# A change to a kernel

A Trainium2 kernel in raw Bass. Each change is traced through the code before it is run; then its result is given, and at the end why.

## The inputs

From the reference program:

~~~python
D_MODEL = 2048
BATCH = 1
SEQ = 256
DEPTH = 2
GDN_HEADS = 16
GDN_HEAD_DIM = 128
GDN_WIDTH = GDN_HEADS * GDN_HEAD_DIM
GDN_CHUNK = 64
CONV_K = 4
CONV_CH = 3 * GDN_WIDTH
SWA_Q_HEADS = 32
SWA_KV_HEADS = 4
SWA_HEAD_DIM = 64
SWA_GROUP = SWA_Q_HEADS // SWA_KV_HEADS
SWA_WIDTH = SWA_Q_HEADS * SWA_HEAD_DIM
SWA_KV_WIDTH = SWA_KV_HEADS * SWA_HEAD_DIM
WINDOW = 128
SWA_BLOCK = 128
ROPE_THETA = 10000.0
NORM_EPS = 1e-6
L2_EPS = 1e-6
SPLIT_SIZES = (CONV_CH, GDN_HEADS, GDN_HEADS, GDN_WIDTH,
               SWA_WIDTH, SWA_KV_WIDTH, SWA_KV_WIDTH, SWA_WIDTH,
               D_MODEL, D_MODEL)
IN_COLS = CONV_CH + 2 * GDN_HEADS + GDN_WIDTH + 2 * SWA_WIDTH + 2 * SWA_KV_WIDTH + 2 * D_MODEL
DEPTH_2 = 1
GRID_W = 64
D_ATTN = D_MODEL // 2
HEAD_DIM = 128
N_ATTN_HEADS = D_ATTN // HEAD_DIM
WIN_R = 8
WIN_C = 16
D_REC = D_MODEL - D_ATTN
REC_BLOCKS = 8
REC_BLOCK_W = D_REC // REC_BLOCKS
CONV_W = 4
C_RG = 8.0
D_IN_PROJ = 3 * D_ATTN + 2 * D_REC
D_PLE = 256
def setup_inputs(seed=0):
    out = dict(first_inputs(seed))
    for name, value in second_inputs(seed + 1).items():
        if name != "x":
            out[name + "_2"] = value
    return out
def setup_inputs(seed=0):
    import zlib
    import numpy as np
    out = dict(_drawn_inputs(seed))
    spreads = {}
    factors = {'norm_w': 3.577,
     'gdn_norm_w': 4.21,
     'swa_sinks': 8.0,
     'g_mix_pre_2': 2.748,
     'rpb_2': 8.0,
     'b_rg_a_2': 60.222,
     'b_rg_i_2': 30.931,
     'g_attn_out_2': 17.029,
     'g_rec_out_2': 16.956,
     'g_mix_post_2': 3.901,
     'g_ffn_pre_2': 3.738,
     'g_ffn_post_2': 18.267,
     'g_ple_pre_2': 32.152,
     'g_ple_post_2': 25.147,
     'conv_b_2': 4.267}
    for name, (base, spread) in spreads.items():
        noise = np.random.default_rng([zlib.crc32(name.encode()), seed]).standard_normal(out[name].shape)
        drawn = base * np.exp(spread * noise) if base else spread * noise
        out[name] = __import__('jax').numpy.asarray(drawn.astype(out[name].dtype))
    for name, factor in factors.items():
        out[name] = (out[name] * factor).astype(out[name].dtype)
    return out
~~~

## The kernel

This version passes the check below. Parts that the changes do not touch are left out, as marked.

~~~python
import itertools
from contextlib import ExitStack
import numpy as np
import concourse.bass as bass
from concourse import mybir
F32 = mybir.dt.float32
F32R = mybir.dt.float32r
I32 = mybir.dt.int32
ALU = mybir.AluOpType
ACT = mybir.ActivationFunctionType
AX = mybir.AxisListType
P = 128
D = 2048
KT = D // P
T = 256
# ... lines 16 to 60 left out
    def start(self, who):
        self.seen[who] = []
        if who == "act":
            self.seen["dma"] = []
    def done(self, inst, who, step):
        seen = self.seen.setdefault(who, [])
        assert step not in seen, (self.stage, who, step)
        seen.append(step)
        known = self.places.setdefault(who, [])
        if step not in known:
            known.append(step)
        assert known.index(step) == len(seen) - 1, (self.stage, who, step)
        inst.then_inc(self.sem(who), 16 if who == "dma" else 1)
# ... lines 74 to 79 left out
    def wait(self, eng, who, step, run=0):
        known = self.places.get(who, [])
        at = known.index(step) + 1 if step in known else 1
        unit = 16 if who == "dma" else 1
        eng.wait_ge(self.sem(who), (run * len(known) + at) * unit + (1 if who in self.seeded else 0))
def build_program(nc, places, x_t, c_t, pos, stream, ada, ple_w, ple_x, rg_w, rpb, consts, params, params2, out_t, until=None):
    ctx = ExitStack()
    with ctx:
        def sb(name, shape, dt=F32):
            return ctx.enter_context(nc.sbuf_tensor(name, shape, dt))
# ... lines 90 to 92 left out
        Y = sb("Y", [P, KT, T])
        H = sb("H", [P, KT, 2, T], F32R)
        O = sb("O", [P, KT, 2, T], F32R)
        Hh, Hl, Oh, Ol = H[:, :, 0, :], H[:, :, 1, :], O[:, :, 0, :], O[:, :, 1, :]
# ... lines 97 to 102 left out
        WS = sb("WS", [P, 7168])
# ... lines 104 to 112 left out
        PB = [ctx.enter_context(nc.psum_tensor(f"bank{i}", [P, 512], F32)) for i in range(8)]
        G = PB[0:2]
# ... lines 115 to 140 left out
        half_used = sem("half_used")
        tile_ready = sem("tile_ready")
        tile_taken = sem("tile_taken")
# ... lines 144 to 167 left out
        st_end = [stage("end_a", seeded=("dve",)), stage("end_b", seeded=("dve",))]
# ... lines 169 to 201 left out
        def pe_half(pe, q, sbk, k, fill, bank, xh, xl, between=None, tiles=None, each=None):
            out = G[bank]
            pe.wait_ge(lo_ready, q * 8 + (2 * sbk + k + 1))
            if k == 0:
                pe.wait_ge(tile_taken, fill + 1)
            s = (2 * sbk + k) % 4
            for j in range(KT // 2):
                if j == KT // 4 and between:
                    between()
                kt = k * (KT // 2) + j
                if tiles and kt % 4 == 0:
                    tiles(kt // 4)
                if each:
                    each(kt)
                wh, wl = Wh[:, s, j * P:(j + 1) * P], Wl[:, s, j * P:(j + 1) * P]
                first, last = kt == 0, kt == KT - 1
                pe.matmul(out[:, 0:T], wh, xh[:, kt, :], start=first, stop=False)
                pe.matmul(out[:, 0:T], wh, xl[:, kt, :], start=False, stop=False)
                mm = pe.matmul(out[:, 0:T], wl, xh[:, kt, :], start=False, stop=last)
            mm.then_inc(half_used, 1)
        def pe_wide(pe, q, sbk, k, fill, bank, x, tiles=None):
            out = G[bank]
            pe.wait_ge(lo_ready, q * 8 + (2 * sbk + k + 1))
            if k == 0:
                pe.wait_ge(tile_taken, fill + 1)
            s = (2 * sbk + k) % 4
            for j in range(KT // 2):
                kt = k * (KT // 2) + j
                if tiles and kt % 4 == 0:
                    tiles(kt // 4)
                wh, wl = Wh[:, s, j * P:(j + 1) * P], Wl[:, s, j * P:(j + 1) * P]
                pe.matmul(out[:, :], wh, x[:, kt, :, :], start=kt == 0, stop=False)
                mm = pe.matmul(out[:, 0:T], wl, x[:, kt, 0, :], start=False, stop=kt == KT - 1)
            mm.then_inc(half_used, 1)
        def pe_pair(pe, q, fill, x, wide, each, part=(0, KT // 2)):
            if part[0] == 0:
                pe.wait_ge(lo_ready, q * 8 + 3)
                pe.wait_ge(tile_taken, fill + 1)
            for c in range(*part):
                for b in range(2):
                    if c == 0 and b:
                        pe.wait_ge(tile_taken, fill + 2)
                    if c == KT // 4 and b:
                        pe.wait_ge(lo_ready, q * 8 + 4)
                    for kt in (2 * c, 2 * c + 1):
                        if b == 0:
                            each(kt)
                        j, s, out = kt % (KT // 2), 2 * b + kt // (KT // 2), G[b]
                        wh, wl = Wh[:, s, j * P:(j + 1) * P], Wl[:, s, j * P:(j + 1) * P]
                        first, last = kt == 0, kt == KT - 1
                        if wide:
                            pe.matmul(out[:, :], wh, x[:, kt, :, :], start=first, stop=False)
                        else:
                            pe.matmul(out[:, 0:T], wh, x[:, kt, 0, :], start=first, stop=False)
                            pe.matmul(out[:, 0:T], wh, x[:, kt, 1, :], start=False, stop=False)
                        mm = pe.matmul(out[:, 0:T], wl, x[:, kt, 0, :], start=False, stop=last)
                        if b == 0 and kt in (KT // 2 - 1, KT - 1):
                            mm.then_inc(half_used, 1)
            if part[1] == KT // 2:
                mm.then_inc(half_used, 2)
# ... lines 262 to 264 left out
        def dve_tile(dve, q, sbk, fill, bank, dst):
            dve.wait_ge(half_used, q * 8 + (2 * sbk + 2))
            dve.wait_ge(tile_taken, fill + 2)
            return dve.tensor_reduce(dst, G[bank][:, :].rearrange("p (x t) -> p t x", x=2), AX.X, ALU.add).then_inc(tile_taken, 1)
        def act_cast(act, q, sbk, k):
            n = 2 * sbk + 4 + k
            act.wait_ge(landed[(sbk + 2) % 4], (q + ((sbk + 2) // 4 + 1)) * 16)
            act.wait_ge(half_used, q * 8 + (n - 3))
# ... lines 273 to 278 left out
        def act_tile(act, q, sbk):
            act.wait_ge(half_used, q * 8 + (2 * sbk + 2))
        block = ctx.enter_context(nc.Block())
        @block.sync
        def _(sp):
# ... lines 284 to 287 left out
            sp.dma_start(Y[:, 0:1, :].bitcast(I32), pos).then_inc(const_in, 16)
# ... lines 289 to 372 left out
        def act_mod_norm(act, l):
# ... lines 374 to 376 left out
            for j in range(KT):
                S.wait(act, "dve", f"a{j}", l)
                S.done(act.activation(Hh[:, j, :], Y[:, j, :], ACT.Identity, bias=MOD[:, j:j + 1]), "act", f"hi{j}")
        def dve_mod_norm(dve, l):
# ... lines 381 to 384 left out
            def low(j):
                S.wait(dve, "act", f"hi{j}", l)
                S.done(dve.scalar_tensor_tensor(Hl[:, j, :], Y[:, j, :], MOD[:, j:j + 1], Hh[:, j, :].bitcast(F32), ALU.add, ALU.subtract), "dve", f"lo{j}")
            for j in range(KT):
                S.done(dve.scalar_tensor_tensor(Y[:, j, :], X[:, j, :], NW[:, j:j + 1], RS[:, 0, :], ALU.mult, ALU.mult), "dve", f"a{j}")
# ... lines 390 to 395 left out
        def act_square(act, S, j, w):
            if j > 3:
                S.wait(act, "dve", f"acc{max(j - 4, 1)}")
            S.done(act.activation(SQ[:, j % 4, :], Y[:, j, :], ACT.Square), "act", f"sq{j}")
            S.wait(act, "act", f"sq{j}")
            S.done(act.activation(Y[:, j, :], Y[:, j, :], ACT.Identity, scale=w[:, j:j + 1], bias=const("zero")), "act", f"w{j}")
# ... lines 402 to 415 left out
        def act_rstd(act, S, src, to, count, name, wait=None):
# ... lines 417 to 419 left out
            S.done(act.activation(RS[:, to, :], src, ACT.Ln, bias=const("eps"), scale=1.0 / count), "act", f"ln_{name}")
            S.wait(act, "act", f"ln_{name}")
            S.done(act.activation(RS[:, to, :], RS[:, to, :], ACT.Exp, scale=-0.5, bias=const("zero")), "act", name)
        def dve_post(dve, S):
            S.wait(dve, "act", "rstd")
            def scaled(g):
                S.done(dve.tensor_tensor(Y[:, 4 * g:4 * g + 4, :], Y[:, 4 * g:4 * g + 4, :], RS[:, 0:1, :].to_broadcast([P, 4, T]), ALU.mult), "dve", f"t{g}")
            def added(g):
                S.wait(dve, "dve", f"t{g}")
                S.done(dve.tensor_tensor(X[:, 4 * g:4 * g + 4, :], X[:, 4 * g:4 * g + 4, :], Y[:, 4 * g:4 * g + 4, :], ALU.add), "dve", f"x{g}")
# ... lines 430 to 435 left out
        def act_raw_high(act, S, post, w, squares):
            def square(g):
                S.done(act.activation(squares[:, 4 * g:4 * g + 4, :], X[:, 4 * g:4 * g + 4, :], ACT.Square), "act", f"sq{g}")
            for n, (a, b) in enumerate(LATE_GROUPS):
                post.wait(act, "dve", f"x{a}")
                for j in range(a, b):
                    S.done(act.activation(Hh[:, j, :], X[:, j, :], ACT.Identity, scale=w[:, j:j + 1], bias=const("zero")), "act", f"hi{j}")
# ... lines 443 to 459 left out
        def dve_post_low(dve, post, S, w):
            S.start("dve")
            post.wait(dve, "act", "rstd")
            def scaled(n):
                a, b = LATE_GROUPS[n]
                post.done(dve.tensor_tensor(Y[:, a:b, :], Y[:, a:b, :], RS[:, 0:1, :].to_broadcast([P, b - a, T]), ALU.mult), "dve", f"t{a}")
            def added(n):
                a, b = LATE_GROUPS[n]
                post.wait(dve, "dve", f"t{a}")
                post.done(dve.tensor_tensor(X[:, a:b, :], X[:, a:b, :], Y[:, a:b, :], ALU.add), "dve", f"x{a}")
            def low(a, b):
                for j in range(a, b):
                    S.wait(dve, "act", f"hi{j}")
                    S.done(dve.scalar_tensor_tensor(Hl[:, j, :], X[:, j, :], w[:, j:j + 1], Hh[:, j, :].bitcast(F32), ALU.mult, ALU.subtract), "dve", f"lo{j}")
# ... lines 474 to 492 left out
        def act_high(act, S, w, first, last):
            for j in range(first, last):
                S.wait(act, "dve", f"t{group_of(j, first)}")
                S.done(act.activation(Hh[:, j, :], Y[:, j, :], ACT.Identity, scale=w[:, j:j + 1], bias=const("zero")), "act", f"hi{j}")
        def dve_scaled(dve, S, src, rs, first, last):
            j = first
            while j < last:
                n = 2 if j < first + 4 else 4
                yield range(j, j + n), S.done(dve.tensor_tensor(Y[:, j:j + n, :], src[:, j:j + n, :], rs.to_broadcast([P, n, T]), ALU.mult), "dve", f"t{j}")
                j += n
        def dve_lower(dve, S, w, j, high="act"):
            S.wait(dve, high, f"hi{j}")
            S.done(dve.scalar_tensor_tensor(Hl[:, j, :], Y[:, j, :], w[:, j:j + 1], Hh[:, j, :].bitcast(F32), ALU.mult, ALU.subtract), "dve", f"lo{j}")
# ... lines 506 to 518 left out
        def act_setup(act):
# ... lines 520 to 522 left out
            S.done(act.activation(NW[:], CA[:], ACT.Tanh, scale=0.5), "act", "tanh_c")
# ... lines 524 to 526 left out
        def dve_setup(dve):
# ... lines 528 to 530 left out
            S.done(dve.tensor_copy(rx[:, 0, :], Y[:, 0, :].bitcast(I32)), "dve", "pos")
# ... lines 532 to 665 left out
        def dve_gate(dve, l):
            st_gm.start("dve")
            st_gm.wait(dve, "pe", "sums", l)
            st_gm.done(dve.tensor_tensor(MOD[:, 32:48], B[1][:, 0:16], PAR[:, l, bass.ds(PAR_AT["ada_b"][0] + 32, 16)], ALU.add), "dve", "gate")
            st_gm.wait(dve, "dve", "gate", l)
# ... lines 671 to 676 left out
        few = O[:, 14:16, :, :].rearrange("p a b c -> p (a b c)").rearrange("p (k c) -> p k c", c=4 * HEADS)
        pick = [SEC_X[0:4 * HEADS, 32 + x * HEADS:32 + (x + 1) * HEADS] for x in range(2)]
        def pe_pre(pe, l):
            S, q, f = st_pre, l * Q_LAYER, l * TILES
            S.start("pe")
            pe_pair(pe, q, f, H, False, mod_normed(pe, l))
            S.wait(pe, "dve", "few_low", l)
            for kt in range(KT):
                i = pe.matmul(B[4][0:4 * HEADS, :], few[:, kt, :], H[:, kt, :, :], start=kt == 0, stop=kt == KT - 1)
# ... lines 686 to 691 left out
            for b in range(2, 4):
                for k in range(2):
                    pe_half(pe, q, b, k, f + b, b % 2, Hh, Hl)
# ... lines 695 to 711 left out
        def act_pre(act, l):
# ... lines 713 to 716 left out
            for b in range(4):
# ... lines 718 to 720 left out
                if b == 2:
                    S.wait(act, "pe", "picked", l)
                    S.done(act.activation(ba[:, 0, :], B[5][0:HEADS, 0:T], ACT.Identity, scale=-1.0, bias=const("zero")[0:HEADS]), "act", "beta")
# ... lines 724 to 728 left out
                    S.done(act.activation(ba_abs, ba_abs, ACT.Exp, scale=-1.0), "act", "exp_b")
# ... lines 730 to 733 left out
                act_tile(act, q, b)
                if b == 0:
                    act.wait_ge(tile_taken, f + 2)
                act.copy((vt[:, b, :] if b < 2 else kx[:, b - 2, :]), G[b % 2][:, 0:T]).then_inc(tile_taken, 1)
# ... lines 738 to 777 left out
        def dve_keys(dve, l):
# ... lines 779 to 784 left out
            for h in range(2):
                half = slice(64 * h, 64 * h + 64)
                for to in range(2):
                    S.done(dve.tensor_tensor(KR[64 * to:64 * to + 64, h::2, :], kc[half], ks[half], ALU.add), "dve", f"k_rot{h}{to}")
# ... lines 789 to 794 left out
        def tok(a, c, half=None):
            if half is not None:
                return TOK[:, a, :].rearrange("p (c h t) -> p c h t", h=2, t=2)[:, bass.ds(c, 1), :, half].rearrange("p c h -> p (c h)").unsqueeze(2).to_broadcast([P, 2, P])
# ... lines 798 to 814 left out
        def pe_gdn(pe, l, i, fresh, chain):
# ... lines 816 to 920 left out
            for n in range(16):
# ... lines 922 to 924 left out
                pe_half(pe, q + b // 4, b % 4, k, l * TILES + 4 + i * 8 + b, b % 2, Hh, Hl, between=lambda: between(n))
        def act_gdn(act, l, i, fresh, chain):
# ... lines 927 to 934 left out
            def work(n):
                if n == 0:
                    S.done(act.activation(zs, zin, ACT.Tanh, scale=0.5), "act", "tanh_z")
# ... lines 938 to 961 left out
                if n == SCAN + 4:
                    act_table(act, LN_EXP)
                    S.wait(act, "pe", "ossq", r)
                    S.done(act.activation(osq, B[4][:, :].rearrange("p (a b) -> p a b", b=T), ACT.Ln, scale=1.0 / P, bias=const("eps")), "act", "o_ln")
                    S.wait(act, "act", "o_ln", r)
                    S.done(act.activation(osq, osq, ACT.Exp, scale=-0.5, bias=const("zero")), "act", "o_rs")
                if n == SCAN + 6:
                    S.wait(act, "dve", "o_out", r)
                    S.done(act.copy(Oh[:, bass.ds(c * 2, 2), :], ot), "act", "o_hi")
            def front(n):
# ... lines 972 to 975 left out
                if n == (SCAN + 2 if chain else SCAN + 1):
                    F.wait(act, "dve", "conv3_3", f)
                    F.done(act.activation(tm2, cs2, ACT.Tanh, scale=0.5), "act", "tanh")
# ... lines 979 to 981 left out
                if n == (SCAN + 5 if chain else SCAN + 4):
# ... lines 983 to 987 left out
                    for h in range(2):
                        F.wait(act, "act", f"ln{h}", f)
                        F.done(act.activation(tm2[:, 2 * h:2 * h + 2, :], tm2[:, 2 * h:2 * h + 2, :], ACT.Exp, scale=-0.5,
                                              bias=const("zero" if h else "lnq")), "act", f"rs{h}")
                    F.wait(act, "pool", "E2", f)
                    F.done(act.activation(E[:, :, :], E[:, :, :], ACT.Exp, scale=-1.0), "act", "decay")
                if n == (SCAN + 6 if chain else SCAN + 5):
                    F.wait(act, "dve", "conv5_3", f)
                    F.done(act.activation(tv, cs[:, 4:6, :], ACT.Tanh, scale=0.5), "act", "tanh_v")
            for n in range(16):
# ... lines 998 to 1003 left out
                if k and fresh:
                    if chain and b == 6:
                        S.wait(act, "dve", "zs", r)
                    act_tile(act, q + b // 4, b % 4)
                    dst = cin[:, b, 3:3 + T] if b < 6 else zin[:, b - 6, :]
                    act.copy(dst, G[b % 2][:, 0:T]).then_inc(tile_taken, 1)
                elif k:
                    if b == 0:
                        F.wait(act, "dve", "qkn", r)
                    act_tile(act, q + b // 4, b % 4)
                    act.activation(gates8[:, b, :], G[b % 2][:, 0:T], ACT.Tanh, scale=0.5).then_inc(tile_taken, 1)
# ... lines 1015 to 1048 left out
        def dve_gdn(dve, l, i, fresh, chain):
# ... lines 1050 to 1068 left out
            def before(n):
# ... lines 1070 to 1073 left out
                elif LEVEL <= n < LEVEL + PACKED:
# ... lines 1075 to 1090 left out
            def after(n):
# ... lines 1092 to 1101 left out
                if n == 1:
                    for m in range(2):
                        S.wait(dve, "pe", "k_tok", r)
                        half = slice(1 - m, 4, 2)
                        S.done(dve.tensor_tensor(u4(tok3[:, m, :])[:, half, :], u4(B[2][:, :])[:, half, :], tok((2, 4)[m], c, 1 - m), ALU.mult), "dve", f"kt{m}")
                if LEVEL <= n < LEVEL + PACKED:
# ... lines 1108 to 1115 left out
                    elif s == 16:
# ... lines 1117 to 1141 left out
                if n == SCAN + 7:
                    S.wait(dve, "act", "o_hi", r)
                    S.done(dve.tensor_tensor(Ol[:, bass.ds(c * 2, 2), :], ot, Oh[:, bass.ds(c * 2, 2), :].bitcast(F32), ALU.subtract), "dve", "o_lo")
# ... lines 1145 to 1165 left out
                if n == (SCAN + 7 if chain else SCAN + 5):
                    F.wait(dve, "act", "tanh_v", f)
                    F.done(dve.scalar_tensor_tensor(cs[:, 4:6, :], tv, 1.0, cs[:, 4:6, :], ALU.add, ALU.mult), "dve", "silu_v")
            for n in range(16):
                if chain:
                    before(n)
                if n or not chain:
                    late = 1 if chain else 0
                    dve_low(dve, q + (n - late) // 8, (n - late) // 2 % 4, (n - late) % 2)
                if chain:
                    after(n)
                if fresh:
                    front(n)
# ... lines 1179 to 1184 stand in the diff
            q, f = end_at(l, half)
            def ready(kt):
                if half == 0 and kt == KT - 2:
                    st_gdn.wait(pe, "dve", "o_lo", l * PAIRS + PAIRS - 1)
                if half and kt in (4, 10):
# ... lines 1190 to 1211 stand in the diff
                st_swa.wait(act, "dve", "lo3", l * KV + KV - 1)
                st_y.start("act")
            slabs(act, l, -1)
            for b in range(24):
                if half and b == 23:
# ... lines 1217 to 1231 stand in the diff
        def dve_y(dve, l, g):
            st_y.wait(dve, "act", f"hi{g}", l)
            st_y.done(dve.tensor_tensor(Hl[:, 4 * g:4 * g + 4, :], Y[:, 4 * g:4 * g + 4, :],
                                        Hh[:, 4 * g:4 * g + 4, :].bitcast(F32), ALU.subtract), "dve", f"lo{g}")
        def dve_end(dve, l, half):
            S = st_end[half]
            S.start("dve")
            q, f = end_at(l, half)
            slabs = (dve_gate_slabs, dve_next_slabs)[half]
            if half:
                st_y.start("dve")
            for b in range(24):
                late = b == 0 or half and b == 23
                if half and b == 23:
                    dve_y(dve, l, 0)
                dve_low(dve, q + b // 4, b % 4, 0)
                if half and b == 23:
                    dve_y(dve, l, 1)
                if not late:
                    dve_low(dve, q + b // 4, b % 4, 1)
# ... lines 1252 to 1267 stand in the diff
                if late:
                    dve_low(dve, q + b // 4, b % 4, 1)
                slabs(dve, l, b)
        qx, zx, qr, zsb = ws(0, 4, T), ws(1024, 4, T), ws(2048, 4, T), ws(3072, 4, T)
        Pm = [ws(4096, 2, 384), ws(4864, 2, 384)]
        qs = ws(0, 4, T, of=gm_more)
        PT = ws(5632, 2, 384)
        kg, vg = ws(6400, T), ws(6656, 2, 64)
        of = ws(6784, T)
        small = ws(7040, 128)
        mx, negm, den, esink = small[:, 0:4], small[:, 4:8], small[:, 8:12], small[:, 12:16]
        def pe_swa(pe, l, g, chain):
            S, q = st_swa, l * Q_LAYER + Q_PRE + Q_GDN + Q_END + 2 * g
# ... lines 1281 to 1318 left out
            if not chain:
                pe_half(pe, q, 0, 0, f0, 0, Hh, Hl)
            for n in range(1, 16):
# ... lines 1322 to 1324 left out
                pe_half(pe, q + b // 4, b % 4, k, f0 + b, b % 2, Hh, Hl)
# ... lines 1326 to 1329 left out
            pe_half(pe, q + 2, 0, 0, f0 + 8, 0, Hh, Hl, between=(lambda: before(17)) if chain else None)
        def act_swa(act, l, g, chain):
# ... lines 1332 to 1336 left out
            def work(n):
                t = n // 4
                if n == 0:
                    S.done(act.activation(zsb, zx, ACT.Tanh, scale=0.5), "act", "tanh_z")
                    S.done(act.copy(vg, VB[:, :, bass.ds(c * 64, 64)]), "act", "vg")
                if n % 4 == 2 and n > 2:
                    S.wait(act, "dve", f"o{t - 1}", r)
                    S.done(act.copy(Oh[:, bass.ds(c * 4 + t - 1, 1), :].rearrange("p a b -> p (a b)"), of), "act", f"hi{t - 1}")
                if n % 4 == 2 and n < 16:
                    S.wait(act, "dve", f"negm{t}", r)
                    for h in range(2):
                        for x, (a, b) in enumerate(((0, 128), (128, 384))):
                            m = 2 * h + x
                            S.done(act.activation(Pm[t % 2][:, h, a:b], Pm[t % 2][:, h, a:b], ACT.Exp, scale=0.125,
# ... lines 1351 to 1362 left out
                    act.dma_start(qs[to:to + 32], qx[of_:of_ + 32]).then_inc(turned_in, 16)
            for n in range(16):
                if chain:
                    work(n)
                b, k = n // 2, n % 2
                if n < 15:
                    act_cast(act, q + b // 4, b % 4, k)
                if n == 8 and not (isinstance(g, int) and g == KV):
                    swap()
                if k:
                    if chain and b in (0, 2):
                        st_rot.wait(act, "dve", f"turned{b // 2}", r)
                    if chain and b == 4:
                        S.wait(act, "dve", "rot", r)
                    act_tile(act, q + b // 4, b % 4)
                    if b == 0:
                        act.wait_ge(tile_taken, l * TILES + 100 + g * 8 + 2)
                    if isinstance(g, int) and g == KV:
                        act.activation(gates8[:, b, :], G[b % 2][:, 0:T], ACT.Tanh, scale=0.5).then_inc(tile_taken, 1)
                        if n == 15:
                            act_cast(act, q + 1, 3, 1)
                        continue
                    dst = qx[:, b, :] if b < 4 else zx[:, b - 4, :]
                    act.copy(dst, G[b % 2][:, 0:T]).then_inc(tile_taken, 1)
                    if n == 15:
                        if chain:
                            work(16)
                        act_cast(act, q + 1, 3, 1)
            if not isinstance(g, int) or g < KV:
                act.wait_ge(tile_taken, l * TILES + 100 + g * 8 + 8 + 2)
            if chain and isinstance(g, int) and g == KV:
                work(16)
            if not isinstance(g, int) or g < KV:
# ... lines 1396 to 1399 left out
        def dve_swa(dve, l, g, chain):
# ... lines 1401 to 1444 left out
            def after(n):
                if n % 4 == 2 and n > 2:
# ... lines 1447 to 1449 left out
                    S.done(dve.tensor_tensor(Ol[:, at, :].rearrange("p a b -> p (a b)"), of, Oh[:, at, :].rearrange("p a b -> p (a b)").bitcast(F32), ALU.subtract), "dve", f"lo{t}")
# ... lines 1451 to 1475 left out
        def act_out(act, l):
            (st_fin if l else st_stat).start("act")
            q0 = END_B + Q_END
            def squares(j, a, b, name):
# ... lines 1480 to 1482 left out
                elif j >= 2:
                    st_stat.wait(act, "pe", f"sum{j - 2}", l + 1)
                st_stat.done(act.activation(out_sq[j % 2][:, a:b, :], X[:, 4 * j + a:4 * j + b, :], ACT.Square), "act", name)
            def both(t):
# ... lines 1487 to 1491 left out
                S.done(act.activation(fin_sq[:, t % 4, 1, :], X[:, t, :], ACT.Square, scale=sec("final", t, 1)), "act", f"sqw{t}")
            for t in range(4 * Q_OUT):
# ... lines 1494 to 1497 left out
                if l:
                    if t:
                        both(t - 1)
                elif j and b == 1:
                    squares(j - 1, 0, 4, f"sq{j - 1}")
            if l:
                both(4 * Q_OUT - 1)
# ... lines 1505 to 1507 left out
        def dve_out(dve, l):
            q0 = END_B + Q_END
            S = st_fin
            def both(t):
# ... lines 1512 to 1522 left out
            for t in range(4 * Q_OUT):
# ... lines 1524 to 1529 left out
                dve.wait_ge(half_used, q * 8 + 2 * b + 2)
                dve.wait_ge(tile_taken, f + 2)
                dve.scalar_tensor_tensor(X[:, t, :], G[b % 2][:, 0:T], MOD[:, 32 + t:33 + t], X[:, t, :], ALU.mult, ALU.add).then_inc(tile_taken, 1)
# ... lines 1533 to 1535 left out
                if l and t > 1:
                    both(t - 1)
# ... lines 1538 to 1541 left out
        def pe_out(pe, l):
            q0 = END_B + Q_END
            for j in range(Q_OUT):
                for b in range(4):
                    if j + b == 0:
                        pe_pair(pe, l * Q_LAYER + q0, l * TILES + 164, H, False,
                                lambda kt: st_y.wait(pe, "dve", f"lo{kt // 4}", l) if kt % 4 == 0 else None)
                    for k in range(2 if j or b > 1 else 0):
                        pe_half(pe, l * Q_LAYER + (q0 + j), b, k, l * TILES + (164 + j * 4 + b), b % 2, Hh, Hl)
# ... lines 1551 to 1569 left out
        def act_final(act):
# ... lines 1571 to 1573 left out
            S.done(act.activation(RS[:, 1, :], RS[:, 1, :], ACT.Ln, bias=TOK[:, 0, 0:1], scale=1.0 / D), "act", "ln2")
            S.wait(act, "act", "ln2")
            S.done(act.activation(RS[:, 1, :], RS[:, 1, :], ACT.Exp, scale=-0.5, bias=const("zero")), "act", "r2")
            S.done(act.activation(RS[:, 0, :], B[0][:, 0:T], ACT.Ln, bias=const("eps"), scale=1.0 / D), "act", "ln1")
            S.wait(act, "act", "ln1")
            S.done(act.activation(RS[:, 0, :], RS[:, 0, :], ACT.Exp, scale=-0.5, bias=const("zero")), "act", "r1")
# ... lines 1580 to 1596 left out
        def pe_na(pe):
            S = st_na
            S.start("pe")
            for h in range(HN + 1):
# ... lines 1601 to 1608 left out
                for n in range(6):
                    if h == n == 0:
                        pe_pair(pe, Q2, F2, H, False, normed(pe, st_n[0]))
                    if h or n > 3:
                        b, k = 3 * h + n // 2, n % 2
                        pe_half(pe, Q2 + b // 4, b % 4, k, F2 + b, b % 2, Hh, Hl)
# ... lines 1615 to 1632 left out
        def act_na(act):
            S = st_na
            S.start("act")
            for h in range(HN + 1):
                x = (h - 1) % 2
                for n in range(6):
# ... lines 1639 to 1654 left out
                    if h and n == 5:
                        S.wait(act, "pe", f"pv{h - 1}")
                        S.done(act.copy(Y[:, bass.ds(h - 1, 1), :].rearrange("p a b -> p (a b)"), B[3][:, 0:T]), "act", f"o{h - 1}")
# ... lines 1658 to 1661 left out
                    if k:
# ... lines 1663 to 1669 left out
                        act_tile(act, q, b % 4)
                        src = G[b % 2][:, 0:T]
# ... lines 1672 to 1675 left out
                        elif n == 5:
# ... lines 1677 to 1730 left out
        def act_rgset(act):
# ... lines 1732 to 1736 left out
            S.done(act.activation(SEC_X[:, 48:64], SEC_X[:, 48:64], ACT.Exp, scale=-1.0), "act", "exp")
# ... lines 1738 to 1762 left out
        def ple_bank(j):
            bank = (G[0], G[1], B[5])[j // 2] if j < 6 else B[(j - 6) // 2] if j < 14 else B[5]
# ... lines 1765 to 1777 left out
        def act_ple(act, tiles):
            S = st_ple
            for j in tiles:
                S.wait(act, "pe", f"ple{j | 1}")
                S.done(act.activation(ple[j], ple_bank(j), ACT.Copy, scale=0.5), "act", f"ple{j}")
# ... lines 1783 to 1785 left out
        def act_rec_square(act, j):
# ... lines 1787 to 1795 left out
            S.done(act.activation(rec_sq(j), Y[:, j, :], ACT.Square), "act", f"sq{j}")
# ... lines 1797 to 1804 left out
        def pe_rg(pe, i, gemm, chain):
# ... lines 1806 to 1814 left out
            for b in range(4):
                if gemm and (i or b == 3):
                    for k in range(2):
                        pe_half(pe, i + Q_R, b, k, i * 4 + (F_R + b), b % 2, Hh, Hl)
# ... lines 1819 to 1831 left out
            if i == Q_RG:
# ... lines 1833 to 1835 left out
                pe_pair(pe, Q_M, F_M, H, True, normed(pe, st_n[1]), part=(0, 4))
# ... lines 1837 to 1840 left out
        def act_rg(act, i, gemm, chain):
# ... lines 1842 to 1845 left out
            for b in range(4):
                if chain and b == 0:
# ... lines 1848 to 1853 left out
                    S.done(act.activation(gel, gel, ACT.Tanh, scale=0.7978845608028654), "act", "gel_tanh")
# ... lines 1855 to 1858 left out
                if chain and b == 2:
                    S.wait(act, "dve", "log_a", r)
                    S.done(act.activation(aa, ga_t, ACT.Exp), "act", "a")
                    S.done(act.activation(hh, ga_t, ACT.Exp, scale=2.0), "act", "a2")
                    S.wait(act, "act", "a2", r)
                    S.done(act.activation(ga_t, ga_t, ACT.Tanh), "act", "tanh_la")
                    act_table(act, ROOTS)
                last_tile = i == Q_RG - 1 and b == 3
                if last_tile:
                    act_tile(act, i + Q_R, b)
                    act.copy(rg_dst(b), G[b % 2][:, 0:T]).then_inc(tile_taken, 1)
                if gemm and (i or b == 3):
                    act_cast(act, i + Q_R, b, 0)
                if chain and b == 2:
                    S.wait(act, "dve", "expm1", r)
                    S.done(act.activation(hh, hh, ACT.Sqrt, scale=-1.0), "act", "root")
                if gemm and (i or b == 3):
                    act_cast(act, i + Q_R, b, 1)
                if chain and b == 1:
                    for m in range(2):
                        S.wait(act, "pe", f"gates{m}", r)
                        for x, dst in enumerate((ga_t, gi_t)):
                            for z in range(2):
                                S.done(act.activation(dst[:, 2 * m + z, :], B[2 * m + x][:, z * T:(z + 1) * T], ACT.Tanh, scale=0.5,
                                                      bias=hb[:, bass.ds(r * 2 + (16 * x + 8 * z + m), 1)]), "act", f"gate{m}_{x}_{z}")
# ... lines 1884 to 1886 left out
                if gemm and (i or b == 3) and not last_tile:
                    if chain and b == 0:
                        S.wait(act, "dve", "gel", r)
                    act_tile(act, i + Q_R, b)
                    act.copy(rg_dst(b), G[b % 2][:, 0:T]).then_inc(tile_taken, 1)
# ... lines 1892 to 1896 left out
        def dve_rg(dve, i, gemm, chain):
# ... lines 1898 to 1901 left out
            for b in range(4):
# ... lines 1903 to 1937 left out
                if chain and b == 3:
# ... lines 1939 to 1945 left out
                    S.done(dve.tensor_tensor(xc, hh[:, 0::2, :], hh[:, 1::2, :], ALU.add), "dve", "both")
                    S.wait(dve, "dve", "both", r)
                    S.done(dve.scalar_tensor_tensor(Y[:, bass.ds(r * 2 + 8, 2), :], xc, 0.25, gel, ALU.mult, ALU.mult), "dve", "rec")
# ... lines 1949 to 1958 left out
                if chain and b == 0:
                    if i == Q_RG:
                        st_n[1].start("dve")
                        st_n[1].wait(dve, "act", "ra")
                        for _ in dve_scaled(dve, st_n[1], Y, RS[:, 0:1, :], 0, 8):
                            pass
                if chain and b == 1:
                    for m in range(2):
                        for z in range(2):
                            S.wait(dve, "act", f"gate{m}_0_{z}", r)
                            x = dve.tensor_scalar(ga_t[:, 2 * m + z, :], ga_t[:, 2 * m + z, :], 1.0, lam4[:, bass.ds(r * 2 + (8 * z + m), 1)], ALU.add, ALU.mult)
                            S.done(x, "dve", "log_a" if m and z else f"la{m}{z}")
                    if i == Q_RG:
                        for j in range(8):
                            st_n[1].wait(dve, "dve", f"t{group_of(j, 0)}")
                            st_n[1].done(dve.tensor_scalar(Hh[:, j, :], Y[:, j, :], mixed_w[:, j:j + 1], None, ALU.mult), "dve", f"hi{j}")
        fg, ft, fu = ws(0, 4, T), ws(1024, 4, T), ws(2048, 4, T)
        fo = ws(4096, 4, T)
        def pe_gu(pe, q, f, run):
            pair = isinstance(run, int)
            if pair:
                pe_pair(pe, q, f, H, True, normed(pe, st_n[2]))
            for b in range(2 if pair else 0, 8):
                for k in range(2):
                    pe_wide(pe, q + b // 4, b % 4, k, f + b, b % 2, H)
                    if run == 0 and b == 2 and k == 1:
                        pe_squares(pe, st_n[2], SQX[0])
        def act_gu(act, q, f, run):
# ... lines 1987 to 1989 left out
            for b in range(8):
# ... lines 1991 to 1994 left out
                if b % 2:
                    S.wait(act, "dve", f"s{b}", run)
                    S.done(act.activation(ft[:, b // 2, :], fg[:, b // 2, :], ACT.Tanh, scale=0.5), "act", f"t{b}")
        def act_hidden(act, f, run, par_):
            S = st_gu
            S.wait(act, "dve", "f", run)
            S.done(act.copy(Oh[:, 4 * par_:4 * par_ + 4, :], fo), "act", "hi")
        def dve_gu(dve, q, f, run):
            st_gu.start("dve")
            for b in range(8):
# ... lines 2005 to 2008 left out
                dve_tile(dve, q + b // 4, b % 4, f + b, b % 2, (fu if b % 2 else fg)[:, b // 2, :])
# ... lines 2010 to 2019 left out
        def dve_hidden(dve, f, run, par_, parts=(0, 1, 2)):
# ... lines 2021 to 2028 left out
            if 2 in parts:
                S.wait(dve, "act", "hi", run)
                S.done(dve.tensor_tensor(Ol[:, 4 * par_:4 * par_ + 4, :], fo, Oh[:, 4 * par_:4 * par_ + 4, :].bitcast(F32), ALU.subtract), "dve", "lo")
        def pe_dn(pe, q, f, run, par_, hidden):
            st_gu.wait(pe, "dve", "lo", run)
            for b in range(4):
                for k in range(2):
# ... lines 2036 to 2038 left out
                    for t in range(2):
                        for x in range(4):
                            at = (t * 4 + x) * P
                            o = G[k][:, t * T:(t + 1) * T]
                            wh, wl = Wh[:, s, at:at + P], Wl[:, s, at:at + P]
                            ah, al = Oh[:, 4 * par_ + x, :], Ol[:, 4 * par_ + x, :]
# ... lines 2045 to 2047 left out
                    m.then_inc(half_used, 1)
        FSQ, FACC = ws(0, 2, 2, T), ws(1024, 2, T)
        def act_ff_square(act, h):
# ... lines 2051 to 2053 left out
            elif h > 2:
                S.wait(act, "dve", f"acc{h - 2}")
            dst = FACC if h == 0 else FSQ[:, h % 2]
            S.done(act.activation(dst, Y[:, 2 * h:2 * h + 2, :], ACT.Square), "act", f"sq{h}")
            S.wait(act, "act", f"sq{h}")
            for j in (2 * h, 2 * h + 1):
                S.done(act.activation(Y[:, j, :], Y[:, j, :], ACT.Identity, scale=sec("ffn_post", j, 1), bias=const("zero")), "act", f"w{j}")
# ... lines 2061 to 2088 left out
        def dve_dn(dve, q, f, run, par_, hidden):
            for b in range(4):
                for k in range(2):
                    h = 2 * b + k
                    dve.wait_ge(half_used, q * 8 + (h + 1))
                    dve.wait_ge(tile_taken, f + (h + 2))
                    dve.tensor_tensor(Y[:, 2 * h:2 * h + 2, :], Y[:, 2 * h:2 * h + 2, :], G[k][:, :].rearrange("p (a b) -> p a b", b=T), ALU.add).then_inc(tile_taken, 1)
# ... lines 2096 to 2113 left out
        def pe_mix(pe):
            pe_pair(pe, Q_M, F_M, H, True, normed(pe, st_n[1]), part=(4, 8))
            for b in range(2, 4 * Q_MIX):
                for k in range(2):
                    pe_wide(pe, Q_M + b // 4, b % 4, k, F_M + b, b % 2, H)
# ... lines 2119 to 2130 left out
        def dve_mix(dve):
            S = st_p[0]
            S.start("dve")
            for b in range(4 * Q_MIX):
# ... lines 2135 to 2138 left out
                dve_tile(dve, q, b % 4, F_M + b, b % 2, Y[:, b, :])
# ... lines 2140 to 2143 left out
        def pe_gate(pe):
            pe_pair(pe, Q_P, F_P, H, False, normed(pe, st_n[3]))
            for b in range(2, 4 * Q_PLE):
                for k in range(2):
                    pe_half(pe, Q_P + b // 4, b % 4, k, F_P + b, b % 2, Hh, Hl)
                    if b == 2 and k == 1:
                        pe_squares(pe, st_n[3], SQX[1])
        def act_gate(act):
            S = st_p[2]
            S.start("act")
            for b in range(2):
                act_cast(act, Q_P, b, 0)
                act_tile(act, Q_P, b)
                act.wait_ge(tile_taken, F_P + b + 2)
                act.copy(pg[:, b, :], G[b][:, 0:T]).then_inc(tile_taken, 1)
# ... lines 2159 to 2163 left out
            S.done(act.activation(pg[:, 0:2, :], pg[:, 0:2, :], ACT.Tanh, scale=0.5), "act", "gate1")
            S.wait(act, "dve", "y0")
            act_square(act, S, 0, sec("ple_post"))
            for b in range(2, 4 * Q_PLE):
# ... lines 2168 to 2171 left out
                S.done(act.activation(pg[:, b % 4, :], pg[:, b % 4, :], ACT.Tanh, scale=0.5), "act", f"gate{b}")
# ... lines 2173 to 2177 left out
        def dve_gated(dve):
            S = st_p[2]
            S.start("dve")
            def gated(b):
                S.wait(dve, "act", f"gate{max(b, 1)}")
                S.done(dve.scalar_tensor_tensor(Y[:, b, :], pg[:, b % 4, :], 1.0, ple[b], ALU.add, ALU.mult), "dve", f"y{b}")
            def scaled(b):
                if b > 3:
                    S.wait(dve, "dve", f"y{b - 4}")
                dve.wait_ge(half_used, (Q_P + b // 4) * 8 + (2 * (b % 4) + 2))
                dve.wait_ge(tile_taken, F_P + b + 2)
                dve.tensor_tensor(pg[:, b % 4, :], G[b % 2][:, 0:T], RS[:, 1, :], ALU.mult).then_inc(tile_taken, 1)
# ... lines 2190 to 2370 left out
def constants():
# ... lines 2372 to 2397 left out
    half = np.float32(32)
# ... lines 2399 to 2405 left out
def stream_of(x):
# ... lines 2407 to 2429 left out
    gate, up = blocks(np.asarray(x["w_ffn_gate_2"][0])), blocks(np.asarray(x["w_ffn_up_2"][0]))
# ... lines 2431 to 2468 left out
    for core in (scratch, nc):
# ... lines 2470 to 2481 left out
~~~

## The check

Each version is built for the chip and then run in the instruction-level simulator with its race detector on. The run must end, and the outputs must be finite and agree with the reference within bounds. A version can fail by a data race, a semaphore race, a deadlock, NaN or inf, wrong values, a read of memory that it has not written, or a refusal by the build. The simulator fills memory that was never written with NaN and refuses most reads of bytes that still belong to an earlier tile. The race detector takes semaphore waits and drains, with what follows from them, as order. Queue order serves between TensorE's matmuls and transposes, except in the row-tile case below; on another engine it does not order a compute instruction's write after an earlier compute instruction's read, whatever the distance. It also counts as data races, when nothing orders them, two engines on one PSUM bank and 32-partition quadrant, reads included; two matmuls from different row tiles of one tiling mode into one bank and quadrant; and two Pool instructions in which different Q7 cores both read or both write the same 16 partitions, the cores being counted from each operand's start partition. A wait on an engine's compute instruction covers its earlier compute instructions. Most reads of SBUF or PSUM bytes last written under another tensor's name are refused, padding included.

## Change 1, to the kernel above

~~~diff
--- before.py
+++ after.py
@@ -1179,6 +1179,7 @@
             if chain:
                 dve_low(dve, q + 1, 3, 1)
         ev, ev2 = ws(0, 2, T), ws(512, 2, T)
+        both = sb("both", [P, 2, T])
         def end_at(l, half):
             return (l * Q_LAYER + (END_A, END_B)[half] + 2, l * TILES + (68, 132)[half] + 8)
         def pe_end(pe, l, half, tail=None):
@@ -1190,22 +1191,24 @@
                     tail(16 if kt == 4 else 17)
                 if half and kt >= KT - 4:
                     st_swa.wait(pe, "dve", f"lo{kt - KT + 4}", l * KV + KV - 1)
-            pe_pair(pe, q, f, O, False, ready)
+            pe_pair(pe, q, f, O, True, ready)
             for b in range(2, 8):
                 for k in range(2):
-                    pe_half(pe, q + b // 4, b % 4, k, f + b, b % 2, Oh, Ol)
+                    pe_wide(pe, q + b // 4, b % 4, k, f + b, b % 2, O)
             def gated(q, f, last=False):
                 for b in range(4):
                     if last and half == 0 and b == 3:
                         pe_gate_sum(pe, l)
                     for k in range(2):
-                        pe_half(pe, q, b, k, f + b, b % 2, *((Oh, Ol) if b % 2 else (Hh, Hl)))
+                        pe_wide(pe, q, b, k, f + b, b % 2, O if b % 2 else H)
             with pe.Fori(0, 3) as j:
                 gated(j + (q + 2), j * 4 + (f + 8))
             gated(q + 5, f + 20, last=True)
         def act_end(act, l, half):
             q, f = end_at(l, half)
             slabs = (act_gate_slabs, act_next_slabs)[half]
+            S = st_end[half]
+            S.start("act")
             if half == 0:
                 st_gdn.wait(act, "dve", "o_lo", l * PAIRS + PAIRS - 1)
             else:
@@ -1217,15 +1220,14 @@
                     act_y(act, l, 0)
                     act_y(act, l, 1)
                 act_cast(act, q + b // 4, b % 4, 0)
+                if b >= 8 and b % 2:
+                    act.wait_ge(tile_taken, f + b + 2)
+                    S.done(act.activation(ev[:, b // 2 % 2, :], ev[:, b // 2 % 2, :], ACT.Tanh, scale=0.5), "act", f"gate{b // 2}")
                 if half and b == 23:
                     act_y(act, l, 2)
                     act_y(act, l, 3)
                 slabs(act, l, b)
                 act_cast(act, q + b // 4, b % 4, 1)
-                if b >= 8 and b % 2 == 0:
-                    act_tile(act, q + b // 4, b % 4)
-                    act.wait_ge(tile_taken, f + b + 2)
-                    act.activation(ev[:, b // 2 % 2, :], G[b % 2][:, 0:T], ACT.Tanh, scale=0.5).then_inc(tile_taken, 1)
         def act_y(act, l, g):
             st_end[1].wait(act, "dve", f"y{4 * g + 3}", l)
             st_y.done(act.copy(Hh[:, 4 * g:4 * g + 4, :], Y[:, 4 * g:4 * g + 4, :]), "act", f"hi{g}")
@@ -1252,16 +1254,26 @@
                 if b < 8 or b % 2:
                     t = b if b < 8 else b // 2 + 4
                     gate = gates8[:, t, :] if b < 8 else ev[:, t % 2, :]
-                    dve.wait_ge(half_used, (q + b // 4) * 8 + 2 * (b % 4) + 2)
-                    dve.wait_ge(tile_taken, f + b + 2)
+                    if half == 0 and t > 1:
+                        S.wait(dve, "dve", f"y{t - 2}", l)
+                    elif t > 1:
+                        S.wait(dve, "dve", f"o{t - 2}", l)
+                    dve_tile(dve, q + b // 4, b % 4, f + b, b % 2, both[:, t % 2, :])
+                    dve.wait_ge(tile_taken, f + b + 3)
+                    if b > 8:
+                        S.wait(dve, "act", f"gate{b // 2}", l)
                     if half == 0:
-                        dve.scalar_tensor_tensor(Y[:, t, :], gate, 1.0, G[b % 2][:, 0:T], ALU.add, ALU.mult).then_inc(tile_taken, 1)
+                        S.done(dve.scalar_tensor_tensor(Y[:, t, :], gate, 1.0, both[:, t % 2, :], ALU.add, ALU.mult), "dve", f"y{t}")
                     else:
                         if t > 1:
                             S.wait(dve, "dve", f"y{t - 2}", l)
-                        dve.scalar_tensor_tensor(ev2[:, t % 2, :], gate, 1.0, G[b % 2][:, 0:T], ALU.add, ALU.mult).then_inc(tile_taken, 1)
-                        dve.wait_ge(tile_taken, f + b + 3)
+                        S.done(dve.scalar_tensor_tensor(ev2[:, t % 2, :], gate, 1.0, both[:, t % 2, :], ALU.add, ALU.mult), "dve", f"o{t}")
+                        S.wait(dve, "dve", f"o{t}", l)
                         S.done(dve.tensor_tensor(Y[:, t, :], Y[:, t, :], ev2[:, t % 2, :], ALU.add), "dve", f"y{t}")
+                elif b >= 8:
+                    if b >= 12:
+                        S.wait(dve, "dve", f"{'o' if half else 'y'}{b // 2 + 2}", l)
+                    dve_tile(dve, q + b // 4, b % 4, f + b, b % 2, ev[:, b // 2 % 2, :])
                 if half and b == 23:
                     dve_y(dve, l, 2)
                     dve_y(dve, l, 3)
~~~

### Trace

1. Hunks in order.
   - Hunk 1 adds SBUF tensor `both` [P,2,T], 2048 bytes per partition.
   - Hunk 2 turns `pe_pair`/`pe_half` in `pe_end` into wide forms on G[0]/G[1], all 512 columns. It also adds `st_end[half].start("act")`.
   - Hunk 3 puts an in-place Tanh on `ev` at odd b>=9 with steps gate4..gate11. It removes ACT's `act_tile`, its tile_taken wait and its evacuation at even b>=8.
   - Hunk 4 makes DVE reduce every bank through `dve_tile` into `both` or `ev`. The gating op now signals y/o steps on st_end instead of tile_taken.

2. Space and names. The new tensor adds 2 KiB, and the other allocations are largely left out, so no total can be formed. The local functions named `both` in `act_out` and `dve_out` do not touch this closure.

3. Wide matmul. `pe.matmul(out[:, :], wh, x[:, kt, :, :], start=first...)` moves 2x256 = 512 columns into one 2 KiB bank, which is legal. The start at kt=0 clears and writes the whole bank, and the `wl` product then adds to columns 0:256. `tensor_reduce` over x=2 gives wh·xh + wl·xh + wh·xl, the same three products as before. It has one PSUM input and SBUF output, legal on VectorE. H and O carry high and low parts in axis 2, both written before the old code read them, so values agree.

4. tile_taken counts. The PE waits fill+1 and a consumer waits fill+2, so after tile b the count is f+b+3. Per half DVE increments 8 (b<8), 8 (odd) and 8 (even): 24, as before. `dve.wait_ge(tile_taken, f + b + 3)` after `dve_tile` therefore waits for that very reduce, which closes the read of `both`. At b=23 the next increment comes from a consumer that itself waits for f+26, so no other increment can meet the wait.

5. ACT Tanh, b=9. It waits f+11, meaning tile 8 is consumed. Tile 8 went to ev slot 8//2%2=0, and the Tanh uses slot 9//2%2=0. DVE at b=9 has t=8, slot 0, and waits gate4. At b=15: Tanh slot 1, tile 14 slot 1, t=11 slot 1. At b=23: gate11, slot 1, t=15. All match.

6. Could this deadlock? At b=9 DVE needs cast(9,1) for its second `dve_low`, and ACT issues that after a Tanh that needs only tile 8, consumed in DVE's iteration 8. At half=1, b=23, the Tanh stands before `act_y(2)` and `act_y(3)`. So gate11 comes before the wait on y15, and DVE's y15 needs no ACT step later than gate11. There is no cycle.

7. Reuse inside the loop. `both[t%2]` is rewritten after a wait on y{t-2} (half 0) or o{t-2} (half 1), exactly its last reader. `ev` at b=12 waits y8/o8, the reader at b=9; b=22 waits y13/o13, the reader at b=19. For b=8 and b=10, half_used follows lo_ready, which follows DVE lows and ACT casts issued after the earlier phase, so older WS users are covered.

8. The removed `act_tile` at b=22: it held ACT until the PE had finished reading H, and `act_y(0)` at b=23 overwrites Hh. `act_cast(22,1)` has sbk=2, k=1, n=9, and waits half_used q*8+6, which is both halves of tile 22. That wait precedes `act_y(0)`, so H is safe.

9. Half 1 leaving: `act_y(3)` waits y15, covering every read of ev, ev2 and `both`. gates8 is last read at t=7, well before `dve_tile(23)`, whose increment covers it.

10. Half 0 leaving. The old last op at b=23 was `scalar_tensor_tensor(... gate ..., G ...)` with `.then_inc(tile_taken, 1)`, so tile_taken = l*TILES+102 meant the read of `ev[:, 1, :]` was over. Now `dve_tile(23)` raises 102 first. Only then does DVE issue y15, reading `gate = ev[:, 1, :]` = WS columns 256..511. Its signal is st_end[0] "dve", and no printed line outside the DVE loop waits for y15 of half 0.

11. Who writes those bytes next? In `act_swa`, `qx = ws(0, 4, T)`, and at b=1 `act.copy(qx[:, 1, :], ...)` writes WS 256..511. With g=0 this follows immediately: f=76, 76+24=100, the swa fill base.
    - At b=0 ACT waits tile_taken 100+2, now met by `dve_tile(23)`. qx[:, 0] overlaps ev slot 0, read by t=14 at b=21, which precedes that reduce and is covered.
    - At b=1 (n=3) ACT waits half_used for tile 101. The PE for that tile waits tile_taken 102 (`dve_tile(23)` again) and lo_ready for swa tile 1.

12. Does lo_ready supply the order? Casts run two tiles ahead (`n = 2 * sbk + 4 + k`), and the lows pair with them. The lows for tile 101 are thus issued at b=23 of half 0. There `late` is false, so `dve_low(...,0)` and `dve_low(...,1)` both precede `dve_tile(23)` and y15. A later low, for tile 102, would cover y15, but tile 101 does not need it. The ACT casts for n=0..3 wait only on landed and half_used in the printed lines, and the chain-only waits are skipped for the first group.

13. So DVE's read of ev slot 1 in y15 and ACT's write of qx[:, 1] have no printed order. In real time two tiles of matmuls separate them, but the detector counts only waits and drains. The heads of `act_cast`'s tail, `act_swa` and the call site are left out; a wait there on a later DVE step could still cover it.

14. Weighing. Values, counts, deadlock and in-loop reuse hold. The one fault found is the early tile_taken release at half 0's last tile: a write after an unordered read across engines on WS 256..511. The forecast is a data race. The remaining doubts are the unseen waits and the unseen space total.

Verdict before the run: it fails with a data race (chance of passing: 35 in 100).

### Result

The version failed with a data race.

~~~text
RaceCondition: Single-core race (core 0)
WRITE(WS) without proper synchronization with prior op READ(WS) which is DVE instruction #900, but this WRITE is only synchronized with DVE instructions through #899.
Prior Instruction I-27680 : DVE TensorScalarPtr wait:S[end_a_act_done]>=8 out=[dt.float32@Y_set+3840:[[4096, 128], [1, 256]]] in=[dt.float32@WS_set+256:[[7168, 128], [1, 256]], 1, dt.float32@both_set+256:[[512, 128], [1, 256]]] op0=AluOpType.add reverse0=False op1=AluOpType.mult reverse1=False apply_transpose=False is_tensor_scalar_addr=False is_scalar_tensor_tensor=True is_tensor_tensor_scan=False negate_second_output=False  update:S[end_a_dve_done]++1
Current Instruction I-21924 : ACT TensorCopy wait:S[half_used]>=204 out=[dt.float32@WS_set+256:[[7168, 128], [1, 256]]] in=[dt.float32@bank1_set:[[512, 128], [1, 256]]]  update:S[tile_taken]++1
~~~

## Trying a fix

Steps 10 to 13 found it. DVE #900 is `y15` of half 0, reading WS 256 after `gate11` (`end_a_act_done` >= 8). #899 is `dve_tile` of tile 23. The ACT write is the `qx[:, 1, :]` copy from bank1. ACT must wait for `y15`.

~~~diff
--- before.py
+++ after.py
@@ -1229,4 +1229,6 @@
                 slabs(act, l, b)
                 act_cast(act, q + b // 4, b % 4, 1)
+            if half == 0:
+                S.wait(act, "dve", "y15", l)
         def act_y(act, l, g):
             st_end[1].wait(act, "dve", f"y{4 * g + 3}", l)
~~~

ACT leaves half 0 only after `y15`, so its later writes to `qx` follow the read of `ev` slot 1. All casts and `gate11` are issued before the new wait, so no cycle arises. No increment or space is added; the count uses the existing seeded `y` steps. Half 1 already waits for its `y15` in `act_y`. The remaining risk is a second fault in half 1 or the next layer, which the first run did not reach. Chance of passing: 84 in 100.

The patched version passed the check.

The run confirms that the wait closes the reported race and that no second fault shows in half 1 or the next layer; the patched version was not run on a chip. The patch cures the fault. It gives up the overlap of `y15` with ACT's first casts after half 0, since only the copy at b=1 needs the order. "#899 is `dve_tile` of tile 23" is likely, not shown: the message does not name that instruction, and waits stand between the two operations.

## Why change 1 failed

In the passing kernel the last gating op read `gate` and `G` and itself carried `.then_inc(tile_taken, 1)`. ACT's wait for `l * TILES + 100 + g * 8 + 2` therefore covered the read of `ev` too. The deciding rule comes from the check as stated, where only semaphore waits and drains, with what follows from them, order two engines, and from the Trainium skill's architecture overview, where engines synchronise only through semaphores.

On a chip nothing guarantees the order. However, tile 101's matmuls must run between the reduce and the copy, so corruption seems improbable (not run).

The trace in hindsight. Steps 10 to 13 decided it, and their finding holds. One clause of step 13 is too strong: two tiles of matmuls need not separate the read from the write, because tile 100's matmuls wait only for `tile_taken` 101 and may run before the reduce of tile 23 ends. Step 12 rested on the left-out body of `dve_low`, and step 13 on the left-out heads of `act_swa` and the call site. The first result settles both: no unseen wait covered the read. It also settles that the build found space for `both`. The trace named no second fault, and the patched version passed with the rest of the change intact.

To carry over. When one op that both drains a PSUM bank and reads an SBUF operand is split, and only the drain keeps the shared count, list every later wait on that count and check which of them also protected the SBUF operand, especially after the loop's last trip.
